# The timetable by which group 4's weight sums are built in four parts during the interleaved stages of groups 5 and 6

A Trainium2 kernel in Tile, reviewed for correctness before it was run.

## The reference

~~~python
import numpy as np
def setup_inputs():
    batch, seq, hidden, n_experts, expert_hidden = 16, 512, 512, 8, 2048
    return {
        "x": np.random.randn(batch, seq, hidden).astype(np.float32),
        "router_logits": np.random.randn(batch, seq, n_experts).astype(np.float32),
        "expert_weights": np.random.randn(n_experts, hidden, expert_hidden).astype(np.float32),
    }
def reference(x: np.ndarray, router_logits: np.ndarray,
              expert_weights: np.ndarray) -> np.ndarray:
    logits_max = np.max(router_logits, axis=-1, keepdims=True)
    probs = np.exp(router_logits - logits_max)
    probs = probs / np.sum(probs, axis=-1, keepdims=True)
    batch, seq, hidden = x.shape
    n_experts = expert_weights.shape[0]
    expert_hidden = expert_weights.shape[2]
    output = np.zeros((batch, seq, expert_hidden), dtype=np.float32)
    for e in range(n_experts):
        expert_out = np.matmul(x, expert_weights[e])
        output += probs[:, :, e:e+1] * expert_out
    return output.astype(np.float32)
import numpy as _np_drawn
_drawn = setup_inputs
def setup_inputs():
    _np_drawn.random.seed(117245765)
    return _drawn()
~~~

## The kernel before

This version passed the check below.

Parts that the change does not touch are left out, as marked.

~~~python
from collections import deque
from contextlib import ExitStack, contextmanager
import concourse.bass as bass
import concourse.tile as tile
from concourse import bass_utils, mybir
from concourse.bass import ds, ts
from concourse._compat import with_exitstack
@with_exitstack
def kernel_body(
    ctx: ExitStack,
    tc: tile.TileContext,
    x: bass.AP,
    router_logits: bass.AP,
    expert_weights: bass.AP,
    out: bass.AP,
):
    nc = tc.nc
    P = 128
    f16 = mybir.dt.float16
    f32 = mybir.dt.float32
    ADD, SUB, MUL = mybir.AluOpType.add, mybir.AluOpType.subtract, mybir.AluOpType.mult
    AX = mybir.AxisListType.X
    B, S, H = x.shape
    E, _, EH = expert_weights.shape
    T = B * S
    C = H // P
    HE = E // 2
    NB = 512
    NH = EH // 2
    WARM = 10
    HQ = 256
    NHQ = T // HQ
    NI = NHQ // 2
# ... lines 34 to 36 left out
    dram = ctx.enter_context(tc.tile_pool(name="dram", bufs=1, space=bass.MemoryType.DRAM))
    wpool = ctx.enter_context(tc.tile_pool(name="wpool", bufs=15))
    zpool = ctx.enter_context(tc.tile_pool(name="zpool", bufs=8))
    spool = ctx.enter_context(tc.tile_pool(name="spool", bufs=3))
    xpool = ctx.enter_context(tc.tile_pool(name="xpool", bufs=10))
    hpool = ctx.enter_context(tc.tile_pool(name="hpool", bufs=12))
    cpool = ctx.enter_context(tc.tile_pool(name="cpool", bufs=1))
    K8 = 2 * C
    BLOCKS = ((0, 0), (1, 0), (0, 1), (1, 1))
    def x_tile():
        return xpool.tile([P, C, HQ], f16, name="xs", tag="x")
    def d_tile():
        return spool.tile([P, K8, HP], f16, name="d", tag="d")
    def h_tile(shape, dtype):
        return hpool.tile(shape, dtype, name="h", tag="h")
    def half():
        return h_tile([P, NB], f32)
    tiny = cpool.tile([P, 1], f32, name="tiny")
    nc.vector.memset(tiny, 0.0)
    nc.scalar.activation(out=tiny, in_=tiny, func=mybir.ActivationFunctionType.Exp)
    with tc.tile_pool(name="psum0", bufs=1, space=bass.MemoryType.PSUM) as psum0:
        zero = h_tile([P, NB], f16)
        nc.vector.memset(zero, 0.0)
        every = psum0.tile([P, 8, NB], f32, name="every")
        for i in range(WARM):
            nc.tensor.matmul(every[:, i % 8, :], zero[:, 0:P], zero, start=True, stop=True)
    psum = ctx.enter_context(tc.tile_pool(name="psum", bufs=6, space=bass.MemoryType.PSUM))
# ... lines 64 to 85 left out
    def bank():
        return psum.tile([P, NB], f32, name="ps", tag="ps")
    def bank2():
        return psum.tile([P, NB], f32, name="pt", tag="pt", bufs=2)
# ... lines 90 to 92 left out
    def new_w():
        return wpool.tile([P, K8, NB], f16, name="w", tag="w")
    def new_u():
        return zpool.tile([P, K8, HQ], f16, name="u", tag="u", bufs=1)
    def new_z():
        return zpool.tile([P, K8, HQ], f16, name="z", tag="z")
# ... lines 99 to 109 left out
    def kept_w(what, kn):
        if (what, kn) not in stored:
            stored[what, kn] = dram.tile([P, K8, NB], f16, name="wd")
# ... lines 113 to 151 left out
    ROWS = ("(p j) h -> p j h", "(j p) h -> p j h")
# ... lines 153 to 162 left out
    lg0 = [cpool.tile([P, 4, E], f32, name=f"lg0_{t}") for t in range(2)]
# ... lines 164 to 166 left out
    ident = cpool.tile([P, P], f16, name="ident")
# ... lines 168 to 177 left out
    def early_p(t):
        if t == 0:
            return softmax(lg0[t], 4, cpool.tile([P, HE, 4], f16, name="ph0"))
        pf = softmax(lg0[t], 4, cpool.tile([P, HE, 4], f32, name="pf0"))
        odd = pf.rearrange("p e (q j) -> p e q j", j=2)[:, :, :, 1]
        tt(odd[:, 0:2], odd[:, 0:2], odd[:, 2:4], ADD)
        ph = cpool.tile([P, HE, 4], f16, name="ph1")
# ... lines 185 to 195 left out
    z0 = [zpool.tile([P, HE, C, P], f16, name="z", tag="z") for j in range(4)]
# ... lines 197 to 205 left out
    ones = cpool.tile([P, P], f16, name="ones")
    nc.vector.memset(ones, 1.0)
    xp1 = [[xpool.tile([P, C, HQ], f16, name=name, tag="x") for name in ("xT", "pT")] for t in range(2)]
# ... lines 209 to 219 left out
    R = 4
    J = HQ // R
    p_dram = dram.tile([NHQ, 3 * HE, HQ], f16, name="p_dram")
# ... lines 223 to 243 left out
    kept = [dram.tile([2, HQ, NB], f32, name=f"kept_{i}") for i in range(NI)]
# ... lines 245 to 278 left out
    SLOT = 1.73
    STEPS = (1, 5, 6, 2, 7, 3, 4)
    HP = HQ // 2
    LAG, LATE, LATE_TWOS = 0.3, 2.6, 1.6
# ... lines 283 to 317 left out
    class XBlock:
# ... lines 319 to 321 left out
        def begin(self):
            if self.t is None and self.h in x_dram:
                self.t = xpool.tile([P, C, HQ], f16, name="xT", tag="x")
                sp(self.t, x_dram[self.h])
            elif self.t is None:
                self.xs = xpool.tile([P, HQ // P, H], f16, name="xs", tag="x")
                pool(self.xs, x_f[ds(self.h * HQ, HQ), :].rearrange("(j p) h -> p j h", p=P))
        def finish(self):
            if self.xs is not None:
                self.t = xpool.tile([P, C, HQ], f16, name="xT", tag="x")
# ... lines 332 to 334 left out
        def store(self):
            if self.new:
                x_dram[self.h] = dram.tile([P, C, HQ], f16, name=f"x_{self.h}")
                sp(x_dram[self.h], self.t)
                self.new = False
    class PBlock:
# ... lines 341 to 343 left out
        def begin(self):
            if self.t is None:
                self.t = xpool.tile([P, HE, HQ], f16, name="pT", tag="x")
# ... lines 347 to 531 left out
    TN = {2: (0, 0), 3: (0, 1), 4: (1, 0), 7: (1, 1)}
# ... lines 533 to 587 left out
    KEPT_Z = 14
    ORDER_7 = (14, 0, 2, 4, 6, 8, 10, 12)
    ND = 7
    ON_BASE = 14
    WITH_KEPT = (5, 1, 7, 9)
# ... lines 593 to 605 left out
    INNER = ((0, 0), (1, 1), (0, 1), (1, 0))
# ... lines 607 to 691 left out
    EARLY = {(5, 0): (5, 3), (8, 0): (8, 3), (11, 0): (11, 3), (11, 1): (12, 3)}
    operand3 = {what: dram.tile([P, K8, HQ], f16, name="operand3") for what in EARLY}
# ... lines 694 to 723 left out
    def by_thirds(stage):
# ... lines 725 to 735 left out
        for n, (p, r) in enumerate(((1, 1), (5, 1), (1, 5), (1, 6), (5, 6), (5, 5), (1, 2),
# ... lines 737 to 748 left out
            if r == 1:
                if left.apart and p == 1:
                    kept_ = zpool.tile([P, 2, NB], f32, name="z", tag="z")
# ... lines 752 to 888 left out
    def run(stage):
# ... lines 890 to 897 left out
        for i in range(n // 2, len(some[0].steps)):
            for p in some:
# ... lines 900 to 907 left out
                if n == late.get(stage, 1):
                    start_loads(stage + 2)
                kept_amid = k5 <= stage < k6 and len(some) == 2
                if n == (11 if kept_amid else 5):
                    store_loads(stage + 1)
                if n == (8 if kept_amid else 7):
                    finish_loads(stage + 2)
    def fetch_at(stage, slot, base, *tns):
        for tn in tns:
            at(stage, slot, lambda tn=tn: base.fetch(tn))
    for q in range(2, 16, 2):
        add(product(1, q), product(1, q + 1))
    xs.clear()
    for q in (2, 4, 0, 6, 8, 10, 12, 14):
        add(product(2, q), product(2, q + 1))
    for q in (*WITH_KEPT, *range(ON_BASE, 16)):
        k = next(i for i, some in enumerate(stages) if products.get((2, q)) in some)
        for slot, tn in zip((8, 10, 12) if q >= ON_BASE else (10, 12, 13), INNER):
            fetch_at(k - 1, slot, bases[2, q], tn)
        fetch_at(k, 3, bases[2, q], INNER[3])
    xs.clear()
    k5 = add(product(5, 0), product(5, 1))
    add(product(6, 0))
    for q in range(1, 15):
        add(product(6, q), product(5, q + 1))
    k6 = add(product(6, 15))
    xs.clear()
    k7 = k6 + 1
    for q in ORDER_7:
        add(product(7, q), product(7, q + 1))
        add(product(4, q), product(4, q + 1))
    xs.clear()
    k3 = add(product(3, 11))
    for q in ((8, 5), (0, 1), (2, 3), (4, 14), (6, 7), (9, 10), (12, 13)):
        add(*(product(3, i) for i in q))
    end = add(product(3, 15))
    for stage in range(k7, k3, 2):
        late[stage] = 11
    late[k3 - 1] = 8
    def claim(of, tn):
        of[tn] = half()
    at(k6 - 1, 7, lambda: claim(products[5, 15].o, (1, 0)))
    def joined(q, tn):
        m1 = bases[6, q]
        m1.task[tn] = later(0.69, lambda: tt(m1.t[tn], m1.t[tn], products[5, q].o[tn], SUB), True)
    for q in range(16):
        k = k5 + 1 + q
        duo = len(stages[k - 1]) == 2
        for slot, tn in zip((2, 4, 6, 7) if duo else (1, 2, 3, 4), INNER):
            fetch_at(k - 1, slot, bases[6, q], tn)
        for tn, where in zip(INNER, ((k - 1, 12), (k - 1, 13), (k - 1, 13), (k, 3)) if duo
                             else ((k - 1, 5), (k - 1, 6), (k - 1, 6), (k, 3))):
            at(*where, lambda q=q, tn=tn: joined(q, tn))
    at(k6 - 1, 8, lambda: queue_left(lefts[7, 14]))
    def queue_halves(q, k, stage):
        for i in range(2):
            lefts[7, q + i].queue_make(k)
        if k == 0:
            if stage in ones_:
                ones_[stage].queue()
            for i in range(2):
                lefts[7, q + i].queue_s2()
    for n, q in enumerate(ORDER_7[1:], 1):
        stage = k7 + 2 * n
        for i in range(2):
            lefts[7, q + i].by_hook = True
            for slot, tn in zip((7, 9, 12, 16), INNER):
                fetch_at(stage - 1 + (slot + i) // 14, (slot + i) % 14, bases[7, q + i], tn)
            for where, k in (((stage - 2, 12 + i), 0), ((stage - 1, 4), 1)):
                at(*where, lambda q=q + i, k=k: lefts[7, q].onto.begin(k))
        for slot, k in ((5, 0), (11, 1)):
            at(stage - 1, slot, lambda q=q, k=k, stage=stage: queue_halves(q, k, stage))
    def wedge(kn, e):
        t = new_w()
        a, b = t[:, ds(0, C), :], t[:, ds(C, C), :]
        rows = ds(e * C, C)
        own = b11[kn][:, rows, :]
        def casts():
            cast_w(12, kn, e, a)
            cast_w(22, kn, e, b)
        def send(what, u):
            pool(kept_w(what, kn)[:, rows, :], u)
        def t3():
            u = new_u().rearrange("p (c two) t -> p c (two t)", two=2)
            tt(u, b, a, SUB)
            send("t3", u)
        def in_place():
            tt(own, own, a, SUB)
        def t2():
            send("b22", b)
            tt(a, b, own, ADD)
            send("t2", a)
        return casts, [t3, in_place, t2]
    def wedge_at(stage, slot, kn, e, then):
        made = []
        def begin():
            casts, made_ = wedge(kn, e)
            casts()
            made.extend(made_)
        def go_on():
            for make in made:
                later(1.22, make)
        at(stage, slot, begin)
        at(*then, go_on)
    b21, t2 = {}, {}
    def cast21(kn):
        b21[kn] = cast_block(21, kn)
    for kn, where in zip(((0, 0), (0, 1), (1, 1), (1, 0)), ((1, 8), (3, 2), (5, 0), (5, 9))):
        at(*where, lambda kn=kn: cast21(kn))
    def sums_at(stage, slot, r, of, ps, first=False):
        def go():
            if right[r].w is None:
                right[r].sums = right[r].build(of)
            for p in ps:
                right[r].queue_sum(right[r].sums, p, first, r == 7)
        at(stage, slot, go)
    sums_at(ND - 1, 5, 2, b21, (5,))
    sums_at(ND - 1, 7, 2, b21, (6,))
    sums_at(ND - 1, 9, 2, b21, (7,))
    sums_at(ND - 1, 12, 2, b21, (4,))
    ODD = 0, 1
    for i, (kn, e) in enumerate((kn, e) for kn in (ODD, (0, 0), (1, 1), (1, 0)) for e in range(2)):
        stage = ND + i - 2 if kn != ODD else 2 + 2 * i
        wedge_at(stage, 2, kn, e, (stage + 1, 0))
    def fetch_at_w(stage, slot, of, what, kn):
        at(stage, slot, lambda: of.__setitem__(kn, fetch_w(what, kn)))
    ORDER = ((0, 0), (0, 1), (1, 1), (1, 0))
    made = {}
    def cast_odd(q):
        made[q] = cast_block(q, ODD)
    def odd_t4():
        def make():
            tt(made[21], made[21], t2[ODD], SUB)
            pool(kept_w("t4", ODD), made.pop(21))
        later(2.29, make)
    def sums_in_place(part, b, r, cost):
        def one(p, o, x, y):
            def make():
                tt(o, x, y, SUB)
                part(p, o)
            return later(cost, make)
        one(5, b[0, 0], b[0, 1], b[0, 0])
        one(7, b[0, 1], b[1, 1], b[0, 1])
        one(6, b[1, 1], b[1, 1], b[0, 0])
        return one(4, b[1, 0], b[1, 0], b[1, 1])
    last2 = k5 - 1
    at(last2, 8, lambda: cast_odd(21))
    for i, kn in enumerate(ORDER):
        fetch_at_w(last2, 2 + 2 * i, t2, "t2", kn)
    for stage, slot, p in ((last2 - 2, 8, 5), (last2 - 1, 6, 6), (last2 - 1, 10, 7), (last2, 1, 4)):
        sums_at(stage, slot, 5, b11, (p,))
    sums_at(last2, 9, 6, t2, (5, 6))
    at(k5, 4, odd_t4)
    sums_at(k5, 5, 6, t2, (7, 4))
    at(k5, 9, lambda: queue_left(stages[k5 + 2][0].left))
    def slots_after(stage, slot, n):
        slot += n
        while slot >= 7 * len(stages[stage]):
            slot -= 7 * len(stages[stage])
            stage += 1
        return stage, slot
    def part_of(what, kn, chunks):
        return kept_w(what, kn)[:, chunks, :]
    last_part = [None]
    def by_parts(stage, slot, every, r, load, between, when):
        for j in range(4):
            b, chunks = {}, ds(2 * j, 2)
            def begin(b=b, j=j, chunks=chunks):
                flush(last_part[0])
                t = new_w()
                for i, kn in enumerate(ORDER):
                    b[kn] = t[:, ds(2 * i, 2), :]
                    load(b[kn], kn, j, chunks)
            def go_on(b=b, chunks=chunks):
                for kn in b:
                    if kn != ODD:
                        between(b[kn], kn, chunks)
            def end(b=b, chunks=chunks):
                last_part[0] = sums_in_place(lambda p, o: pool(part_of((r, p), (0, 0), chunks), o), b, r, 0.69)
            at(*slots_after(stage, slot, j * every), begin)
            if between is not None:
                at(*slots_after(stage, slot, j * every + when[0]), go_on)
            at(*slots_after(stage, slot, j * every + when[-1]), end)
    def cast_part(q):
        def load(t, kn, j, chunks):
            k, n = kn
            pool(t, expert_weights[(q // 10 - 1) * HE + 2 * k + j // 2, ds(j % 2 * 2 * P, 2 * P),
                                   ds((q % 10 - 1) * NH + n * NB, NB)].rearrange("(c p) n -> p c n", p=P))
        return load
    def load_part(what):
        def load(t, kn, j, chunks):
            pool(t, part_of(what, kn, chunks))
        return load
    def load_p4(t, kn, j, chunks):
        (load_part("t4") if kn == ODD else cast_part(21))(t, kn, j, chunks)
    def less_t2(t, kn, chunks):
        def make():
            tt(t, t, t2[kn][:, chunks, :], SUB)
            pool(part_of("t4", kn, chunks), t)
        later(0.69, make)
    by_parts(k5 + 2, 10, 40, 4, load_p4, less_t2, (9, 20))
    RAW = {1: (0, 0), 2: (1, 0), 3: (1, 1)}
    def turnover(stage, place, r, raw, every=3):
        right[r].w = {}
        def fetch(p):
            if p in RAW:
                right[r].w[p] = fetch_w(raw, RAW[p])
            else:
                right[r].w[p] = fetch_w((r, p), (0, 0))
        for i, p in enumerate(STEPS):
            at(*slots_after(stage, place + 1, every * i), lambda p=p: fetch(p))
    t3, ahead = {}, {}
    def begin_ahead():
        ahead[5] = fetch_w("t3", ODD)
    def ahead_part(e):
        ahead[e] = new_u().rearrange("p (c two) t -> p c (two t)", two=2)
        note(nc.scalar.dma_start(out=ahead[e], in_=part_of("t3", (0, 0), ds(e * C, C))))
    def ahead_sum(e):
        o = ahead[5][:, ds(e * C, C), :]
        right[7].task[5] = later(1.22, lambda: tt(o, o, ahead[e], SUB))
    at(k6 - 3, 1, begin_ahead)
    for e, load, go in ((0, (k6 - 3, 2), (k6 - 3, 9)), (1, (k6 - 3, 13), (k6 - 2, 6))):
        at(*load, lambda e=e: ahead_part(e))
        at(*go, lambda e=e: ahead_sum(e))
    for slot, kn in zip((2, 3, 4, 8), ((0, 0), (1, 0), (1, 1), ODD)):
        fetch_at_w(k6 - 1, slot, t3, "t3", kn)
    def build_7():
        right[7].sums = right[7].build(t3)
        right[7].w[5] = ahead[5]
    at(k6 - 1, 9, build_7)
    for stage, slot, p in ((k6 - 1, 11, 6), (k6, 4, 7)):
        sums_at(stage, slot, 7, t3, (p,), p == 6)
    sums_at(k7, 6, 7, t3, (4,), True)
    turnover(k6, 0, 4, "t4")
    def turnover_in_place(r, raw, loads, sums):
        w = right[r].w = {}
        def fetch(p):
            w[p] = fetch_w(raw, RAW.get(p, (0, 1)))
        def make(p):
            if p != 5:
                w[p] = new_w()
            if p == 5:
                flush(right[r].task[7])
            x, y = {7: (3, 5), 5: (5, 1), 6: (3, 5), 4: (2, 6)}[p]
            tt(w[p], w[x], w[y], SUB)
        for p, where in loads:
            at(*where, lambda p=p: fetch(p))
        for p, where in sums:
            def go(p=p):
                right[r].task[p] = later(2.29, lambda: make(p), True)
            at(*where, go)
    turnover_in_place(3, "b22", ((1, (k3 - 2, 4)), (5, (k3 - 2, 6)), (3, (k3 - 2, 9)), (2, (k3 - 2, 13))),
                      ((7, (k3 - 1, 8)), (5, (k3 - 1, 8)), (6, (k3 - 1, 11)), (4, (k3, 3))))
    for q in range(KEPT_Z):
        z_dram[q] = dram.tile([P, 2 * K8, HQ], f16, name=f"z_{q}")
        def keep_z(k, q=q):
            sp(z_dram[q][:, ds(k * K8, K8), :], lefts[6, q].t[k])
        k, half_way = k5 + 1 + q, 7 * len(stages[k5 + q]) * 9 // 14
        at(k - 1, half_way, lambda keep_z=keep_z: keep_z(0))
        at(k, 5, lambda keep_z=keep_z: keep_z(1))
    def load_z(q):
        load = products[3, q].loads[-1]
        load.by_hook = True
        return load.begin
    for stage, slot, q, k in ((k3 - 1, 2, 11, 0), (k3 - 1, 5, 11, 1), (k3 - 1, 7, 8, 0), (k3 - 1, 9, 5, 0),
                              (k3 - 1, 10, 8, 1), (k3 - 1, 12, 5, 1)):
        left = lefts[3, q]
        at(stage, slot, (lambda k=k, left=left: left.load(k)) if (q, k) in EARLY else left.kept.begin)
    at(k3, 0, load_z(0))
    at(k3, 3, load_z(1))
    early_p = {}
    def early_begin(what):
        q, k = what
        early_p[what] = PBlock(2 * q, P2, h_tile([P, 2, HQ], f16))
        sp(early_p[what].t, p_dram[2 * q, ds(P2 + 2 * k, 2), :].partition_broadcast(P))
    def early_make(what):
        q, k = what
        of = lefts[6, q]
        flush(of.task[k])
        u = new_u()
        times(u, 0, of.xb, early_p[what])
        tt(u, u, of.t[k], SUB)
        sp(operand3[what], u)
    for what, (stage, slot) in EARLY.items():
        at(*slots_after(k5 + stage - 1, slot, 7), lambda what=what: early_begin(what))
        at(k5 + stage, slot, lambda what=what: later(2.45, lambda: early_make(what), True))
    third2, third3 = {}, {}
    def third_at(stage, slot, of, r, p):
        def make():
            of[p] = third_sums(right[r].w[p])
        at(stage, slot, lambda: later(2.76, make))
    third_at(1, 5, third, 1, 2)
    for stage in range(2, ND - 1):
        twos[stage] = Twos(*(p.left for p in stages[stage]), third)
        for p in stages[stage]:
            p.two = True
    third_at(ND, 5, third2, 2, 1)
    third_at(ND, 7, third2, 2, 5)
    third_at(k3 - 2, 12, third3, 3, 1)
    third_at(k3 - 1, 9, third3, 3, 5)
    wait_for[k3 - 1] = 9
    wait_for[k3] = 1
    third4 = {}
    def third_places():
        t = new_w().rearrange("p (s c) (h n) -> p s c h n", s=2, h=2)
        small = [t[:, i // 2, :, i % 2] for i in range(4)] + [x_tile() for i in range(2)]
        for p in (1, 5):
            w = right[4].w[p].rearrange("p (k c) (h n) -> p k c h n", k=2, h=2)
            b = {kn: w[:, kn[0], :, kn[1]] for kn in BLOCKS}
            third4[p] = {1: b[0, 0], 2: b[1, 0], 3: b[1, 1], 7: b[0, 1]}
            for r in (5, 6, 4):
                third4[p][r] = small.pop(0)
    def third_sum(p, r):
        def make():
            t = third4[p]
            x, y = {5: (7, 1), 6: (3, 5), 4: (2, 6), 7: (3, 7)}[r]
            tt(t[r], t[x], t[y], SUB)
        later(0.69, make)
    at(k7, 6, third_places)
    for i, r in enumerate((5, 6, 4)):
        for j, p in enumerate((1, 5)):
            at(k7, 8 + 2 * i + j, lambda p=p, r=r: third_sum(p, r))
    for p in (1, 5):
        at(k7 + 1, 6, lambda p=p: third_sum(p, 7))
    ones7 = {}
    def ones_sum(r):
        def make():
            w = right[7].w[1].rearrange("p (k c) (h n) -> p k c h n", k=2, h=2)
            b = {kn: w[:, kn[0], :, kn[1]] for kn in BLOCKS}
            if r == 5:
                ones7.update({1: b[0, 0], 2: b[1, 0], 3: b[1, 1], 7: b[0, 1]})
            if r != 7:
                ones7[r] = d_tile().rearrange("p (c two) t -> p c (two t)", two=2) if r == 4 else x_tile()
            x, y = {5: (7, 1), 6: (3, 5), 4: (2, 6), 7: (3, 7)}[r]
            tt(ones7[r], ones7[x], ones7[y], SUB)
        later(0.69, make)
    ONES = k7 + 6
    for r, where in zip((5, 6, 4, 7), ((ONES - 4, 9), (ONES - 4, 10), (ONES - 2, 9), (ONES - 2, 10))):
        at(*where, lambda r=r: ones_sum(r))
    for stage in range(ONES, k3, 2):
        ones_[stage] = Ones(*(p.left for p in stages[stage]), ones7)
    def add_kept(q, n, t):
        pool(out_f[ds(2 * q * HQ + t * HP, HP), ds(n * NB, NB)], kept[q][n, ds(t * HP, HP), :], accum_op=ADD)
    for n, q in enumerate(q for q in range(ON_BASE) if q not in WITH_KEPT):
        for i in range(4):
            where = (k7 + 2, 18 * n + 4.5 * i) if n < 8 else (k3 + 5, 14 * (n - 8) + 3.5 * i)
            at(*slots_after(where[0], 0, int(where[1])), lambda q=q, i=i: add_kept(q, i // 2, i % 2))
    finish = products[3, 15]
    finish.base = Base(lambda tn: out_rows(15, 0, 1, tn))
    finish.sink = lambda tn, o: sp(out_rows(15, 0, 1, tn), o)
    for slot, tn in zip((6, 8, 10, 12), INNER):
        fetch_at(end - 1, slot, finish.base, tn)
    finish.steps = (1, 5, 6, 3, 7, "2a", 4, "2b")
    cols = {"2a": ds(0, NB // 2), "2b": ds(NB // 2, NB // 2)}
    ends = {}
    def step_at_end(p, step=finish.step):
        if p not in cols:
            return step(p)
        z, w, c = finish.left.op(2), finish.right.op(2), cols[p]
        for k in range(K8):
            mm(ends[p][:, c], z[:, k, :], w[:, k, c], False, k == K8 - 1)
    def post_at_end(p, post=finish.post):
        o = finish.base((0, 0))
        if p == 1:
            for half_, c in cols.items():
                ends[half_] = bank()
                tt(ends[half_][:, c], finish.banks["x"][:, c], o[:, c], ADD)
        elif p in cols:
            c = cols[p]
            rows = out_rows(15, 0, 1, (0, 0))[:, c]
            if p == "2a":
                dve(nc.vector.tensor_copy(o[:, c], ends[p][:, c]))
                sp(rows, o[:, c])
            else:
                act(nc.scalar.copy(o[:, c], ends[p][:, c]))
                note(nc.scalar.dma_start(out=rows, in_=o[:, c]))
        else:
            post(p)
    finish.step, finish.post = step_at_end, post_at_end
    for stage in range(1, ND):
        thirds[stage] = Thirds(*(p.left for p in stages[stage]), third)
    for stage in range(ND + 1, last2):
        thirds[stage] = Thirds(*(p.left for p in stages[stage]), third2)
    def room_w():
        t = new_w().rearrange("p (s c) (two t) -> p s c two t", s=2, two=2)
        return {p: t[:, i // 2, :, i % 2] for i, p in enumerate((5, 6, 3, 7))}
    def room_u():
        u = new_u()
        return {5: u[:, ds(0, C)], 6: u[:, ds(C, C)], 3: x_tile(), 7: x_tile()}
    for stage in range(k7 + 3, k3, 2):
        thirds[stage] = Thirds(*(p.left for p in stages[stage]), third4, room_u, False)
    for stage in range(k3 + 1, end):
        thirds[stage] = Thirds(*(p.left for p in stages[stage]), third3, room_w, False)
    need_first = [right[1].task[p] for p in (6, 7, 4)]
    for p in (2, 3):
        lefts[1, p].queue_make(0)
    queue.append(need_first[0])
    for p in (2, 3):
        lefts[1, p].queue_s2()
    for p in (2, 3):
        lefts[1, p].queue_make(1)
# ... lines 1309 to 1314 left out
_INS = ['x', 'router_logits', 'expert_weights']
_OUTS = [((16, 512, 2048), 'float32')]
def kernel(**inputs):
# ... lines 1318 to 1324 left out
    for name in _INS:
# ... lines 1326 to 1329 left out
        args.append(nc.dram_tensor(f"in_{name}_dram", a.shape, _mybir.dt.from_np(a.dtype), kind="ExternalInput").ap())
    for i, (shape, dtype) in enumerate(_OUTS):
        dt = _mybir.dt.from_np(_np.dtype(dtype))
        args.append(nc.dram_tensor(f"out_{i}_dram", shape, dt, kind="ExternalOutput").ap())
# ... lines 1334 to 1339 left out
~~~

## The change

While products 5 and 6 run in pairs, the kernel prepares the right operand of group 4 in four slices: load four blocks, subtract `t2`, form the four in-place sums, and store them to DRAM for the turnover at `k6`. The change starts this at slot 2 of stage `k5 + 3` and spaces the slices 42 slots apart, which is exactly three paired stages. Every slice then begins, continues and ends at the same slots of its stages. The first three stay clear of the start slots of the early operands in `k5 + 5`, `k5 + 8` and `k5 + 11`.

~~~diff
--- before.py
+++ after.py
@@ -1104,9 +1104,9 @@
         def make():
             tt(t, t, t2[kn][:, chunks, :], SUB)
             pool(part_of("t4", kn, chunks), t)
         later(0.69, make)
-    by_parts(k5 + 2, 10, 40, 4, load_p4, less_t2, (9, 20))
+    by_parts(k5 + 3, 2, 42, 4, load_p4, less_t2, (9, 20))
     RAW = {1: (0, 0), 2: (1, 0), 3: (1, 1)}
     def turnover(stage, place, r, raw, every=3):
         right[r].w = {}
         def fetch(p):
~~~

## The check

The check is the build for the chip, then a run in the instruction-level simulator with its race detector on. The run must end, and the outputs must be finite and agree with the reference within bounds. The ways it can end:

A. it passes
B. a data race: two accesses to the same memory (SBUF, PSUM or DRAM) that nothing orders, a PSUM bank conflict among them
C. a semaphore race: a wait that different increments can meet, or an increment or clear that is not ordered with a wait and can change what the wait sees
D. deadlock or hang: instructions wait on each other for ever, whether the build finds the cycle, the simulator stops, or the run times out
E. NaN or inf turns up in an output or on the way
F. wrong values: finite, but they differ from the reference by more than the check allows
G. a read of memory that was never written or still holds another tile's data, or an access out of bounds
H. the build refuses the kernel: no space, an operand or instruction that the hardware rules do not allow, or a check of the builder such as low-precision accumulation
I. the chip stops the program with an error

## The review, before the run

**New timetable.** Stages `k5+2` to `k5+15` hold two products, so 14 slots each, and `k6 = k5+16`.

| | slice 3 begins | `go_on` | `end` |
|---|---|---|---|
| before | `k5+11` slot 4 | `k5+11` slot 13 | `k5+12` slot 10 |
| after | `k5+12` slot 2 | `k5+12` slot 11 | `k5+13` slot 8 |

`k5+13` is `k6-3`, and `at(k6 - 3, 1, begin_ahead)` takes another weight tile there.

**Weight slots (least trusted).** `wpool` has `bufs=15` under the single tag `w`.
- Group 5 holds seven operands until `product(5, 15)` in `k5+15`.
- Group 6 holds seven until `k6`. Each group has four blocks, one overwritten in place, plus three new sums.
- The current slice's `t = new_w()` is the fifteenth tile.
- `ahead[5] = fetch_w("t3", ODD)` was the fifteenth once the last slice had finished. Before the change, slice 3 ended five slots ahead of it. Now it ends seven slots after it, so the fetch is a sixteenth live tile.

The fetch cannot be given a slot until slice 3's four `tt` sums and their `pool(part_of((r, p), ...), o)` stores have finished. These are queued only at slot 8 of the same stage. The alternative is a release from group 5, whose last use is two stages later.

**Whether the wait resolves.** The sums need only slice 3's loads and `t2`, so there is no cycle through data alone. The danger is queue order.
- If `fetch_w` issues on the pool queue and order is kept, the stores that would free the slot stand behind it.
- If it issues on `sp`, the base fetches at slots 2, 4, 6 and 7 for `bases[6, 13]` stand behind it. They presumably take `half()` tiles of tag `h`.
- First writes of one tag keep code order. The outputs of `product(5, 13)`, also `h` tiles, are first written from slot 3 on, after the first of those fetches in code.
- An evacuation then waits for a base fetch, and the base fetch waits for the `t3` fetch. That fetch waits for slice 3's sums, which come later in code than the evacuation.
- `joined` at slots 12 and 13 is queued with `True`, apparently ahead of other work, and also reads those bases. It can close the same cycle if the slice's sums are still queued.

If the scheduler may move base fetches and stores past the blocked fetch, this is only a stall. The wrappers `note`, `sp`, `pool`, `dve` and `act` are not shown. They look like means of keeping issue order, which makes the cycle likely.

**Checked and found safe.**
- `t2`: `less_t2` skips `ODD`, the block overwritten in place. The other three remain live until `k6`, and the last use is queued at `k5+12` slot 11.
- `t4` for `ODD` is queued for storage by `odd_t4` at `k5` slot 4, well before the first `load_p4`.
- Group 4's stored sums and `t4` are read by `turnover(k6, 0, 4, "t4")`, three stages after the last store. DRAM tile dependencies are tracked.
- Between slices, `flush(last_part[0])` emits the old sums before the next `new_w()`. No such flush guards `begin_ahead`.
- `u` has one buffer. `ahead_part(0)` follows the last early operand. `ahead_sum(0)` is queued after slice 3's sums, so those two do not invert on VectorE.
- `slots_after` stays inside paired stages, so its indices are valid.
- Shapes, dtypes, PSUM banks and arithmetic are unchanged. The PSUM page of the Trainium skill (GpSimd and DMA cannot touch PSUM) is respected, because the slices use only SBUF and DRAM.
- Semaphores are generated from tracked accesses, so a late slice should give a wait, not a race.

**Chances.** A 0.35, B 0.02, C 0.01, D 0.56, E 0.01, F 0.02, G 0.01, H 0.02, I 0.00.

Forecast: D

## The result

The version deadlocked.

~~~text
DeadlockException: Deadlock detected!
Tile w_6576 (needed by I-6577, InstDMACopy from kernel.py::116) is waiting for a slot of tag 'w' (without tag= or offset=, a tile's tag is its name) of pool 'wpool' (bufs=15); all of that tag's slots are held by w_107, w_108, w_109, w_110, w_3645, w_3835, w_3922, w_3952, w_3982, w_4002, w_4009, w_4029, w_4041, w_4190, w_6387.
If the tiles on a line above must be live at the same time, raise bufs= for their tag or give some of them another tag.
  line 1334, in kernel: with _tile.TileContext(nc) as tc:
~~~

## The repair

A later version passed the same check. Against the failing version:

~~~diff
--- before.py
+++ after.py
@@ -1099,19 +1099,19 @@
             pool(t, part_of(what, kn, chunks))
         return load
     def load_p4(t, kn, j, chunks):
         (load_part("t4") if kn == ODD else cast_part(21))(t, kn, j, chunks)
     def less_t2(t, kn, chunks):
         def make():
             tt(t, t, t2[kn][:, chunks, :], SUB)
             pool(part_of("t4", kn, chunks), t)
         later(0.69, make)
-    by_parts(k5 + 3, 2, 42, 4, load_p4, less_t2, (9, 20))
+    by_parts(k5 + 2, 4, 38, 4, load_p4, less_t2, (9, 20))
     RAW = {1: (0, 0), 2: (1, 0), 3: (1, 1)}
     def turnover(stage, place, r, raw, every=3):
         right[r].w = {}
         def fetch(p):
             if p in RAW:
                 right[r].w[p] = fetch_w(raw, RAW[p])
             else:
                 right[r].w[p] = fetch_w((r, p), (0, 0))
         for i, p in enumerate(STEPS):
@@ -1181,22 +1181,29 @@
         early_p[what] = PBlock(2 * q, P2, h_tile([P, 2, HQ], f16))
         sp(early_p[what].t, p_dram[2 * q, ds(P2 + 2 * k, 2), :].partition_broadcast(P))
     def early_make(what):
         q, k = what
         of = lefts[6, q]
         flush(of.task[k])
         u = new_u()
         times(u, 0, of.xb, early_p[what])
         tt(u, u, of.t[k], SUB)
-        sp(operand3[what], u)
+        early_u[what] = u
+    def early_store(what):
+        flush(early_task[what])
+        sp(operand3[what], early_u[what])
+    early_u, early_task = {}, {}
+    def early_queue(what):
+        early_task[what] = later(2.45, lambda: early_make(what), True)
     for what, (stage, slot) in EARLY.items():
         at(*slots_after(k5 + stage - 1, slot, 7), lambda what=what: early_begin(what))
-        at(k5 + stage, slot, lambda what=what: later(2.45, lambda: early_make(what), True))
+        at(k5 + stage, slot, lambda what=what: early_queue(what))
+        at(*slots_after(k5 + stage, slot, 5), lambda what=what: early_store(what))
     third2, third3 = {}, {}
     def third_at(stage, slot, of, r, p):
         def make():
             of[p] = third_sums(right[r].w[p])
         at(stage, slot, lambda: later(2.76, make))
     third_at(1, 5, third, 1, 2)
     for stage in range(2, ND - 1):
         twos[stage] = Twos(*(p.left for p in stages[stage]), third)
         for p in stages[stage]:
~~~

## Which parts matter

Each of these was run through the same check:

- only the part of the repair at lines 1108 to 1108 (from `by_parts(k5 + 3, 2, 42, 4, load_p4, less_t2, (9, 20))`) of the failing version: passed the check
- only the part of the repair at lines 1190 to 1193 (from `sp(operand3[what], u)`) of the failing version: deadlocked, as before

## Why

**The fault** is the new start and spacing in `by_parts(k5 + 3, 2, 42, 4, load_p4, less_t2, (9, 20))`. Each slice takes one tile with `t = new_w()` at its begin. The last readers of that tile, the four `tt` sums and their stores, are queued only at its end, 20 slots later.

Stages `k5+2` to `k5+15` have 14 slots each, and `k6 = k5+16`. Slice `j=3` begins 126 slots after `k5+3` slot 2, which is `k5+12` slot 2. Its end falls at `k5+13` slot 8.

`at(k6 - 3, 1, begin_ahead)` is `k5+13` slot 1. There `ahead[5] = fetch_w("t3", ODD)` takes another tile of tag `w`. That is seven slots before the slice's sums are even queued.

**The count.** The message names 15 holders.
- `w_107` to `w_110` fit the four `b11` blocks.
- The ten from `w_3645` to `w_4190` fit three new sums of group 5, the four `t2` fetches and three new sums of group 6. Both groups are in use until `k5+15` at least.
- That makes 14, and `w_6387` is the slice.

The waiter `w_6576` is 189 numbers after `w_6387`. Two slices lie 42 slots apart. At eight matmuls a slot, as the `for k in range(K8)` loop in `step_at_end` suggests, that is at least 336 instructions. So the pair is not two slices. It fits slice 3 and the `t3` fetch, which are 13 slots apart. Line 116 falls in the lines left out just below `kept_w`, which also fits `fetch_w`.

**The order.** In code, the holder's first write comes first (`k5+12` slot 2). The waiter, the `t3` fetch, comes next (`k5+13` slot 1). The holder's last accesses, the sums and stores, come after it (from slot 8). So the fetch waits for a slot that is freed only by work standing behind it in the code. The other 14 tiles cannot help, because group 5 is still needed by `product(5, 15)` at `k5+15`.

Free reordering could have let the sums pass the blocked fetch. The result shows that something held them back. If `fetch_w` issues on the pool queue and that order is kept, the slice's own stores close the cycle directly. Otherwise it closes in some other way. The wrappers and `fetch_w` are not printed, so this edge is not settled.

**Before the change**, slice 3 ended at `k5+12` slot 10, five slots ahead of the fetch, and the version passed.

**The repair.** `by_parts(k5 + 2, 4, 38, 4, load_p4, less_t2, (9, 20))` puts slice 3 at `k5+10` slot 6 and its end at `k5+11` slot 12. That is 17 slots before the `t3` fetch. This line alone passed. It removes the overlap itself and does not silence the check. The cure still rests on the queue having drained by then, because `begin_ahead` has no flush of its own.

The split of `early_make` into `early_queue` and `early_store` concerns the tiles of tag `u` and the stores into `operand3`. Run without the `by_parts` line, it deadlocked as before, and the `by_parts` line passed without it, so it is no part of this cure.

A flush of `last_part[0]` added to `begin_ahead` in the failing version could not have helped (not run). At slot 1 that entry still belongs to slice 2. Raising `bufs` to 16 would answer the count, but whether SBUF has room is not shown (not run).

## On a chip

The build finds the deadlock, so this version gives no program that could reach a chip. If the same cycle of waits were placed by hand with semaphores, the kernel would hang: the Trainium skill's page "Debugging Trainium Hangs" lists an unsatisfiable set of dependencies or semaphore waits among the causes of kernel hangs.

## The review in hindsight

The review was right in letter and cause. The deciding step was to place both events on the slot scale and count the pool: "Now it ends seven slots after it, so the fetch is a sixteenth live tile." The message bears out the count: 15 holders, 14 of which fit groups 5 and 6, and a single late tile.

It also named the other way out, a release from group 5, and noted that its last use is two stages later.

Two points need a qualification. The chain through base fetches and `h` tiles is one possible closing edge, and no run confirms it. The pool-queue case, which the review also gave, is shorter. And "No such flush guards `begin_ahead`" is true, but it does not point to a remedy. In this version such a flush would have reached only slice 2's entry, because slice 3's sums were queued at slot 8.

## What to carry to other kernels

When work is moved along a timetable, recompute the first write and the last queued access of every tile it takes. Lay them beside the next allocation of the same tag, and count the live tiles at that point against `bufs`. If the next tile's first write stands in the code before the accesses that free the only slot due to come free, do not count on reordering to save it. Here the overlap deadlocked, while ends five and seventeen slots ahead of the next fetch passed.
